# A change to a kernel

A Trainium2 kernel in raw Bass. Each change is traced through the code before it is run; then its result is given, and at the end why.

## The inputs

From the reference program:

~~~python
D_MODEL = 1024
BATCH = 1
SEQ = 256
DEPTH = 1
N_MEM = 256
A_HEADS = 8
A_HEAD_DIM = 64
A_WIDTH = A_HEADS * A_HEAD_DIM
IDX_HEADS = 8
IDX_DIM = 64
TOPK_MAX = 256
Q_BLOCK = 128
CONV_WIDTH = 512
CONV_K = 3
X_HEADS = 4
X_HEAD_DIM = D_MODEL // X_HEADS
D_FF = 2816
ROPE_THETA = 10000.0
EPS = 1e-6
SPLITS = (A_WIDTH, A_HEAD_DIM, A_HEAD_DIM, IDX_HEADS * IDX_DIM, IDX_DIM, IDX_HEADS,
          CONV_WIDTH, CONV_WIDTH, CONV_WIDTH, D_MODEL, D_MODEL)
IN_WIDTH = (A_WIDTH + 2 * A_HEAD_DIM + IDX_HEADS * IDX_DIM + IDX_DIM + IDX_HEADS
            + 3 * CONV_WIDTH + 2 * D_MODEL)
DEPTH_2 = 2
N_A_LAYERS = DEPTH_2 // 2
N_B_LAYERS = DEPTH_2 - N_A_LAYERS
HEAD_DIM = 64
RWKV_HEADS = D_MODEL // HEAD_DIM
D_DECAY_LORA = max(32, int(round(1.8 * D_MODEL ** 0.5 / 32)) * 32)
D_AAA_LORA = max(32, int(round(1.8 * D_MODEL ** 0.5 / 32)) * 32)
D_MV_LORA = max(32, int(round(1.3 * D_MODEL ** 0.5 / 32)) * 32)
GN_EPS = 64e-5
N_Q_HEADS = D_MODEL // HEAD_DIM
def setup_inputs(seed=0):
    out = dict(first_inputs(seed))
    for name, value in second_inputs(seed + 1).items():
        if name != "x":
            out[name + "_2"] = value
    return out
def setup_inputs(seed=0):
    import zlib
    import numpy as np
    out = dict(_drawn_inputs(seed))
    spreads = {}
    factors = {'ffn2_post_g': 3.524,
     'ln_mix_2': 4.888,
     'ln_mlp_2': 3.497,
     'a_w1_2': 8.0,
     'a_w2_2': 8.0,
     'a_a1_2': 4.767,
     'a_a2_2': 4.774,
     'a_gn_g_2': 30.122,
     'a_gn_b_2': 31.937,
     'kv_norm_2': 8.0,
     'k_gain_2': 8.0,
     'b_q_gain_2': 8.0,
     'b_sinks_2': 200.0}
    for name, (base, spread) in spreads.items():
        noise = np.random.default_rng([zlib.crc32(name.encode()), seed]).standard_normal(out[name].shape)
        drawn = base * np.exp(spread * noise) if base else spread * noise
        out[name] = __import__('jax').numpy.asarray(drawn.astype(out[name].dtype))
    for name, factor in factors.items():
        out[name] = (out[name] * factor).astype(out[name].dtype)
    return out
~~~

## The kernel

This version passes the check below. Parts that the changes do not touch are left out, as marked.

~~~python
from contextlib import ExitStack
import numpy as np
import concourse.bass as bass
from concourse import mybir
F32 = mybir.dt.float32
F32R = mybir.dt.float32r
U8 = mybir.dt.uint8
ALU = mybir.AluOpType
ACT = mybir.ActivationFunctionType
AX = mybir.AxisListType.X
P = 128
SEQ = 256
# ... lines 13 to 17 left out
HD = 64
# ... lines 19 to 32 left out
DECAY = float(np.exp(-0.5))
# ... lines 34 to 46 left out
for _n, _w in (("ident", 128), ("cos", 64), ("sin", 64), ("causal", 384), ("invalid", 384), ("dist", 384), ("tri", 129),
               ("ends", 2), ("upper", 512), ("pair", 128), ("ident64", 64)):
# ... lines 49 to 51 left out
LEVELS = 5
HALF = P // 2
def shape_constants():
    c = np.zeros((P, N_CONST), np.float32)
    def put(name, a):
        at, w = CONSTS[name]
        c[:, at:at + w] = a.reshape(P, w)
    i = np.arange(P)
    eye = np.eye(P, dtype=np.float32)
    put("ident", eye)
    inv = np.float32(10000.0) ** (-np.arange(0, HD, 2, dtype=np.float32) / np.float32(HD))
    ang = np.arange(SEQ, dtype=np.float32)[:, None] * inv[None, :]
    put("cos", np.cos(ang).reshape(NT, P, 32).transpose(1, 0, 2).astype(np.float32))
    put("sin", np.sin(ang).reshape(NT, P, 32).transpose(1, 0, 2).astype(np.float32))
    q = np.concatenate([np.repeat(i[:, None], P, 1), np.repeat(i[:, None] + P, SEQ, 1)], 1)
    k = np.concatenate([np.arange(P), np.arange(SEQ)])[None, :]
    put("causal", (k <= q).astype(np.float32))
    put("invalid", np.where(k <= q, 0.0, NONCAUSAL).astype(np.float32))
    dist = q - k
    put("dist", np.where((dist >= 0) & (dist < P), dist, BIG).astype(np.float32))
    s, t = i[:, None], i[None, :]
    before = np.arange(-1, P)[None, :]
# ... lines 74 to 80 stand in the diff
    lev = np.zeros((P, 2, LEVELS + 1, HALF), np.float32)
    for n in range(LEVELS + 1):
        b = 2 ** n
        same = r // (2 * b) == q // (2 * b)
        lev[:, 0, n], lev[:, 1, n] = same & (r // b < q // b), same & (r // b > q // b)
# ... lines 86 to 89 left out
    def one(self, sem=None):
        sem = self.results if sem is None else sem
        if isinstance(sem, Later):
            sem = sem.sem
        self.reached[sem.name] = self.reached.get(sem.name, 0) + 1
        self.last = (sem, self.reached[sem.name])
        return sem, 1
class Later:
    def __init__(self, sem, before):
        self.sem, self.before = sem, before
# ... lines 100 to 107 left out
    def add(self, src, slot=None, parts=None, width=512):
        c = len(self.src)
        slot = self.next if slot is None else slot % SPLIT_SLOTS
# ... lines 111 to 123 left out
def build(nc, a, out):
    with ExitStack() as ctx:
# ... lines 126 to 129 left out
        def sem(name):
            return ctx.enter_context(nc.semaphore(name))
# ... lines 132 to 146 left out
        levels = sb("levels", [P, 2, LEVELS + 1, HALF], U8)
# ... lines 148 to 152 left out
        acc = ps("acc", [P, NT, D])
        gp = ps("gp", [P, NT, 512])
# ... lines 155 to 158 left out
        ident = const("ident")
# ... lines 160 to 186 left out
        def split_hi_one(A, c, loaded, loaded_n, used_n, r, s, parts=None, n=512):
# ... lines 188 to 193 left out
            for n, (j, at, row) in enumerate(parts):
# ... lines 195 to 201 left out
        def split_lo_one(V, c, r, s, parts=None, n=512):
# ... lines 203 to 206 left out
            for n, (j, at, row) in enumerate(parts):
# ... lines 208 to 225 left out
        class Product:
            def __init__(self, w, kts, blocks, gain=None):
                self.blocks, self.kts, self.first = blocks, kts, []
                for c0, n in blocks:
                    self.first.append(len(plan.src))
                    for k in range(0, kts, 2):
                        parts = None if gain is None else [(j, slice(0, n), gain + k + j) for j in range(2)]
# ... lines 233 to 306 left out
        class ToColumns:
            turned, hi, done, done_plain = sem("turned"), sem("cols_hi"), sem("cols_done"), sem("plain_cols_done")
# ... lines 309 to 319 left out
            def pe_token(self, T, t, src, ready):
                T.e.wait_ge(*ready)
                for g in range(2):
# ... lines 323 to 325 left out
                    for k in range(4):
                        mm = T.e.transpose(tp[:, g, k * P:(k + 1) * P], src(t)[:, (4 * g + k) * P:(4 * g + k + 1) * P], ident)
                    mm.then_inc(*T.one(self.turned))
            def act_token(self, A, t, *targets):
                for k in range(self.kts):
                    A.e.wait_ge(self.turned, self.turned0 + 2 * t + k // 4 + 1)
# ... lines 332 to 345 left out
            def pe_wide(self, T, t, g, bank, src, ready):
                T.e.wait_ge(*ready)
                for k in range(4):
                    mm = T.e.transpose(bank[:, k * P:(k + 1) * P], src[:, (4 * g + k) * P:(4 * g + k + 1) * P], ident)
                mm.then_inc(*T.one(self.turned))
            def wide(self, x, t, g):
                return x[:, 4 * g:4 * g + 4, t * P:(t + 1) * P]
            def act_wide(self, A, t, g, bank, x):
                A.e.wait_ge(self.turned, self.turned0 + 2 * t + g + 1)
# ... lines 355 to 363 left out
            def pe_group(self, T, n, src):
                if n >= 2:
                    T.e.wait_ge(*self.done_at(2 * (n - 1)))
                for j in range(2):
                    for t in range(NT):
                        at = (2 * j + t) * P
                        mm = T.e.transpose(tp[:, n % 2, at:at + P], src(2 * n + j, t), ident)
                mm.then_inc(*T.one(self.turned))
# ... lines 372 to 376 left out
            def act_group(self, A, n, x, gain=None):
                A.e.wait_ge(self.turned, self.turned0 + n + 1)
# ... lines 379 to 391 left out
            def act_plain(self, A, x, gain):
                for k in range(self.kts):
                    A.e.wait_ge(self.turned, self.turned0 + k // 2 + 1)
# ... lines 395 to 397 left out
        class PreNorm:
            scaled = sem("norm_scaled")
            def __init__(self, gain, scratch, x, deferred=False, second=None):
                self.rms, self.turn = Rms(), ToColumns(plain=x is None, by_token=deferred, sets=1 if second is None else 2)
                self.gain, self.scratch, self.x, self.deferred = gain, scratch, x, deferred
                self.targets = [(x, gain)] + ([] if second is None else [second])
# ... lines 404 to 486 left out
        class FeedForward:
# ... lines 488 to 569 left out
            def act_middle_token(self, A, i, t):
                if self.gated:
                    A.e.activation(self.silu[:, t, 0:256], gp[:, t, 0:256], ACT.Silu, scale=self.norm.st[:, t:t + 1]).then_inc(self.acted, 1)
                else:
                    A.e.activation(self.silu[:, t, :], gp[:, t, :], ACT.Relu, scale=self.norm.st[:, t:t + 1]).then_inc(self.acted, 1)
# ... lines 575 to 746 left out
            def act_out_token(self, A, t):
                (hi, lo), turned = self.tail_at(t)
                A.e.wait_ge(self.tail_turned, self.tail0 + t + 1)
                A.e.activation(hi, turned, ACT.Copy).then_inc(self.tail_hi, 1)
            def dve_out_token(self, V, t):
                (hi, lo), turned = self.tail_at(t)
                V.e.wait_ge(self.tail_hi, self.tail0 + t + 1)
                V.e.tensor_tensor(lo, turned, hi.bitcast(F32), ALU.subtract).then_inc(self.tail_cols, 1)
# ... lines 755 to 804 left out
        class SetUp:
            def sp(self, sp):
                sp.dma_start(ident, a["consts"][:, 0:P]).then_inc(consts_loaded, 16)
# ... lines 808 to 821 left out
            def sp_rest(self, sp):
                sp.dma_start(consts[:, P:N_CONST], a["consts"][:, P:N_CONST]).then_inc(levels_loaded, 16)
                sp.dma_start(flat(0, 0, 2 * (LEVELS + 1) * HALF), a["levels"]).then_inc(levels_loaded, 16)
            def pe(self, T):
# ... lines 826 to 828 left out
                T.e.transpose(gp[:, 0, 0:n], gain_rows[0][0:n, :], ident[0:n, 0:n]).then_inc(*T.one(gains_turned))
                T.e.transpose(gp[:, 0, n:n + 48], gain_rows[1][0:48, :], ident[0:48, 0:48]).then_inc(*T.one(gains_turned))
            def act(self, A):
                A.e.wait_ge(gains_turned, 2)
                n = GAIN_SPLIT
                A.e.activation(gains[:, 0:n], gp[:, 0, 0:n], ACT.Copy).then_inc(*A.one(gains_ready))
                A.e.activation(gains[:, GAINS["mu"]:GAINS["mu"] + 48], gp[:, 0, n:n + 48], ACT.Copy).then_inc(*A.one(gains_ready))
# ... lines 836 to 839 left out
            def dve_levels(self, V):
                V.e.wait_ge(levels_loaded, 32)
                V.e.tensor_copy(levels[:, :, :, :].rearrange("p a l s -> p (a l s)"), flat(0, 0, 2 * (LEVELS + 1) * HALF)).then_inc(*V.one())
# ... lines 843 to 854 left out
        class Mix:
            BLOCKS = [(512, 512), (1024, 200), (0, 512), (GATE_C, 512), (CONV_IN, 512), (GATE_B, 512),
                      (G_A, 512), (G_A + 512, 512), (G_B, 512), (G_B + 512, 512)]
            def __init__(self):
# ... lines 859 to 868 left out
                self.taken, self.roped, self.turned, self.columns = sem(n + "taken"), sem(n + "roped"), sem(n + "turned"), sem(n + "columns")
# ... lines 870 to 921 left out
            def pe_rows_turn(self, T, bank, slot, at):
# ... lines 923 to 925 left out
                mm.then_inc(*T.one(self.turned))
            def pe_keys_turn(self, T, n, bank, slot, at):
# ... lines 928 to 930 left out
                mm.then_inc(*T.one(self.turned))
# ... lines 932 to 1082 left out
            def act_turned(self, A, n, bank, dst):
                A.e.wait_ge(self.turned, n)
# ... lines 1085 to 1273 left out
            def dve_o_rows(self, V, t):
# ... lines 1275 to 1280 left out
                V.e.tensor_tensor(by_head(self.o_row[t]), by_head(self.side(t)), s.unsqueeze(2).to_broadcast([P, A_HEADS, HD]), ALU.mult).then_inc(*V.one(self.normed))
# ... lines 1282 to 1303 left out
            def dve(self, V):
# ... lines 1305 to 1379 left out
                self.dve_gate_a(V, 1, self.ya1, lambda t: gp[:, t, :])
# ... lines 1381 to 1388 left out
        class MemoryAttention:
            def __init__(self):
# ... lines 1391 to 1398 left out
                self.taken, self.turned, self.columns = Later(mix.taken, 18), Later(mix.turned, 6), Later(mix.columns, 6)
# ... lines 1400 to 1408 left out
            def gp_bank(self, t):
                return gp[:, t, :]
# ... lines 1411 to 1435 left out
            def pe_turn(self, T, n, slot, free):
                T.e.wait_ge(*free)
                for j in range(2):
                    for t in range(NT):
                        k = 2 * (n % 4) + j
                        mm = T.e.transpose(tp[:, n % 2, (2 * j + t) * P:(2 * j + t + 1) * P], rows(slot)[:, t, k * P:(k + 1) * P], ident)
                mm.then_inc(*T.one(self.turned))
            def pe_logits(self, T, n):
                t, g = self.ORDER[n]
                for e in range(2):
                    head = 2 * g + e
                    for j in range(2):
                        mm = T.e.matmul(gp[:, n % 2, e * SEQ:(e + 1) * SEQ], self.q_cols[:, 2 * head + j, t * P:(t + 1) * P],
                                        self.k_cols[:, 2 * head + j, :], start=j == 0, stop=j == 1)
                mm.then_inc(*T.one(self.logit))
            def pe_probs(self, T, head):
# ... lines 1452 to 1454 left out
                for c in range(2):
                    for t in range(NT):
                        mm = T.e.transpose(tp[:, head % 2, (2 * c + t) * P:(2 * c + t + 1) * P], self.probs[:, t, head, c * P:(c + 1) * P], ident)
                mm.then_inc(*T.one(self.p_turned))
            def pe_values(self, T, head):
# ... lines 1460 to 1463 left out
                for j in range(2):
                    for c in range(2):
                        mm = T.e.matmul(gp[:, head % 2, j * SEQ:(j + 1) * SEQ], rows(3)[:, c, head * XHD + j * P:head * XHD + (j + 1) * P],
# ... lines 1467 to 1533 left out
            def act_turn(self, A, n):
                A.e.wait_ge(*stage(self.turned, n + 1))
                x, k = (self.k_cols if n < 4 else self.q_cols), 2 * (n % 4)
                A.e.activation(x[:, k:k + 2, :].rearrange("p k s -> p (k s)"), tp[:, n % 2, :], ACT.Copy).then_inc(*A.one(self.columns))
            def act_exp(self, A, n):
                t, g = self.ORDER[n]
                A.e.wait_ge(*stage(self.maxed, n + 1))
                for e in range(2):
                    head = 2 * g + e
                    at = 4 * t + head
                    A.e.activation(self.probs[:, t, head, :], gp[:, n % 2, e * SEQ:(e + 1) * SEQ], ACT.Exp, scale=XHD ** -0.5,
# ... lines 1545 to 1548 left out
            def act_o(self, A, head):
                A.e.wait_ge(*stage(self.o, head + 1))
                A.e.activation(XA[0][:, 2 * head:2 * head + 2, :].rearrange("p k s -> p (k s)"), gp[:, head % 2, :], ACT.Copy).then_inc(*A.one(self.o_hi))
# ... lines 1552 to 1628 left out
            def dve_max(self, V, n):
# ... lines 1630 to 1632 left out
                V.e.tensor_reduce(m, gp[:, n % 2, :].rearrange("p (h m) -> p h m", h=2), AX, ALU.max, negate=True).then_inc(*V.one())
                V.e.wait_ge(*V.last)
                V.e.tensor_scalar(m, m, XHD ** -0.5, None, ALU.mult).then_inc(*V.one(self.maxed))
            def dve_normed(self, V, n):
# ... lines 1637 to 1641 left out
                V.e.tensor_tensor(p, p, s.unsqueeze(2).to_broadcast([P, 2, SEQ]), ALU.mult).then_inc(*V.one(self.normed))
            def dve_o(self, V, head):
                V.e.wait_ge(*stage(self.o_hi, head + 1))
                at = slice(2 * head, 2 * head + 2)
                hi = XA[0][:, at, :].rearrange("p k s -> p (k s)").bitcast(F32)
                V.e.tensor_tensor(XA[1][:, at, :].rearrange("p k s -> p (k s)"), gp[:, head % 2, :], hi, ALU.subtract).then_inc(*V.one(self.o_done))
# ... lines 1648 to 1692 left out
        class TimeMix:
            R, K, V, W, A, G = range(6)
            GROUPS = R_HEADS // 4
            def __init__(self):
# ... lines 1697 to 1711 left out
                self.prev, self.prev_exp, self.rows_ready, self.turned = sem(n + "prev"), sem(n + "prev_exp"), sem(n + "rows_ready"), sem(n + "turned")
                self.cols, self.pairs, self.masked, self.a_mat = sem(n + "cols"), sem(n + "pairs"), sem(n + "masked"), sem(n + "a_mat")
                self.identity, self.first_x, self.first_y = sem(n + "identity"), sem(n + "first_x"), sem(n + "first_y")
                self.z, self.z_done = [sem(f"{n}z{x}") for x in range(2)], [sem(f"{n}z_done{x}") for x in range(2)]
# ... lines 1716 to 1722 stand in the diff
                self.taken = Later(mix.taken, 30)
                self.h_cols, self.xx, self.xs, self.xs_low = cols(0), cols(1), cols(7), cols(6)
                self.wa = flat(2, 0, 1024).rearrange("p (k n) -> p k n", k=KT)
                self.wa_mu = flat(5, 0, 1024).rearrange("p (k n) -> p k n", k=KT)
# ... lines 1727 to 1741 left out
                self.fm = [[place[:, 1024 * s:1024 * (s + 1)].rearrange("p (j a s) -> p j a s", j=2, a=4) for s in range(2)]
                           for place in (arena[1][:, :], xb[1])]
                self.mt = [place.rearrange("p (m a s) -> p m a s", m=4, a=4) for place in (arena[0][:, :], xb[0])]
                front = mid_f[1]
                self.x_inv = [by_head(flat(3, 0, 256)), by_head(front[:, 0:256])]
                self.y_inv = [by_head(flat(3, 256, 256)), by_head(front[:, 256:512])]
                self.z_buf = [by_head(gain_b[1][:, 512:768]), by_head(front[:, 512:768])]
                self.rhs_buf = [by_head(gain_b[1][:, 0:256]), by_head(flat(3, 1024, 256))]
                self.u_buf = [by_head(gain_b[1][:, 256:512]), by_head(flat(3, 1792, 256))]
# ... lines 1751 to 1802 left out
            def bank(self, q):
                if q == 1:
                    return lambda t: acc[:, t, 0:512]
                return lambda t: (tp if q in (3, 5) else gp)[:, t, :]
# ... lines 1807 to 1810 left out
            def part(self, x, t, g):
# ... lines 1812 to 1814 left out
            def dve_h_cols(self, V, g):
                at = GAINS["ln_mix"] + 4 * g
                V.e.wait_ge(*stage(self.h_turned, g + 1))
                V.e.tensor_tensor(self.part(self.h_cols, 0, g), self.turned_part(g), gains[:, at:at + 4].unsqueeze(2).to_broadcast([P, 4, P]),
# ... lines 1819 to 1826 left out
            def dve_mix_part(self, V, t, g):
                ks, at = slice(4 * g, 4 * g + 4), t * P
# ... lines 1829 to 1840 left out
            def dve_lo_part(self, V, t, g):
                V.e.wait_ge(self.mixed_hi, 2 * t + g + 1)
                V.e.tensor_tensor(self.part(XA[1], t, g), self.part(self.xs, t, g), self.part(XA[0], t, g).bitcast(F32), ALU.subtract).then_inc(*V.one(self.mixed_lo))
            def act_hi_part(self, A, t, g):
                A.e.wait_ge(self.mixed, 2 * t + g + 1)
                A.e.activation(self.part(XA[0], t, g), self.part(self.xs, t, g), ACT.Copy).then_inc(*A.one(self.mixed_hi))
# ... lines 1847 to 1857 left out
            def dve_fold(self, V):
                V.e.wait_ge(self.lora1_loaded, 64)
                for e, n in enumerate((self.W, self.A)):
                    at = GAINS["mu"] + 8 * n
                    V.e.tensor_tensor(self.wa_mu[:, :, 64 * e:64 * e + 64], self.wa[:, :, 64 * e:64 * e + 64],
                                      gains[:, at:at + 8].unsqueeze(2).to_broadcast([P, KT, 64]), ALU.mult).then_inc(*V.one(self.mixed if e else None))
# ... lines 1864 to 1915 left out
            def act_diag(self, A, t):
                A.e.wait_ge(self.pre.rms.ready, NT * self.pre.rms.n + t + 1)
                A.e.activation(self.scaled_ident[:, t, :], ident, ACT.Copy, scale=self.pre.rms.st[:, t:t + 1]).then_inc(*A.one(self.diag))
# ... lines 1919 to 1931 left out
            def pe_r_token(self, T, t, g):
                r = self.prods[0]
                T.e.wait_ge(self.mixed_lo, 2 * t + g + 1)
                for m in range(2 * g, 2 * g + 2):
                    c = r.first[0] + m
                    T.e.wait_ge(lo_done, c + 1)
                    for j in range(2):
                        k = 2 * m + j
                        mm = product(T.e, gp[:, t, :], XA, k, t, plan.split[c], j, 0, 512, k == 0, k == KT - 1)
                    if t == NT - 1:
                        mm.then_inc(chunk_used, 1)
            def pe_wa(self, T):
                T.e.wait_ge(self.lora1_loaded, 64)
                T.e.wait_ge(self.mixed, self.MADE_WA)
                for n, (w, x) in enumerate(((self.wa, self.h_cols), (self.wa_mu, self.xx))):
# ... lines 1947 to 1995 left out
            def pe_rows(self, T):
# ... lines 1997 to 2019 left out
                self.pe_sum(T, 0, lambda b: gp[:, b, :], const("tri")[:, 0:P], self.prev)
# ... lines 2021 to 2023 left out
                self.pe_sum(T, 1, lambda b: gp[:, b, :], const("tri")[:, 0:P], self.prev)
# ... lines 2025 to 2030 left out
            def dve_kk_raw(self, V, b):
# ... lines 2032 to 2034 left out
                V.e.tensor_tensor(self.kk_part(7, b), self.kk_part(5, b), gain_b[1][:, b * 512:(b + 1) * 512].unsqueeze(1).to_broadcast([P, NT, 512]),
# ... lines 2036 to 2042 left out
            def dve_kk_rows(self, V, b):
                V.e.wait_ge(self.kk_rstd, b + 1)
                x = self.by_row_head(self.kk_part(7, b))
                s = self.kk_stat(b).rearrange("p (t h) -> p t h", t=NT).unsqueeze(3).to_broadcast([P, NT, 8, HD])
# ... lines 2047 to 2083 left out
            def pool_rows(self, G):
                for b in range(2):
                    G.e.wait_ge(self.kk_ss, b + 1)
                    s = self.kk_stat(b)
                    G.e.tensor_tensor(s, s, half[:, 0:1].to_broadcast([P, 16]), ALU.pow).then_inc(*G.one(self.kk_rstd))
# ... lines 2089 to 2099 left out
            def act_prev(self, A, t):
                A.e.wait_ge(self.prev, t + 1)
                A.e.activation(rows(0)[:, t, :], gp[:, :, :].rearrange("p b n -> p (b n)"), ACT.Exp).then_inc(*A.one(self.prev_exp))
# ... lines 2103 to 2124 left out
                self.act_decays(A, 1)
                self.take_v_token(A, 0)
                self.act_prev(A, 1)
                A.e.wait_ge(*A.last)
                A.e.activation(self.decay_end, self.decay_end, ACT.Exp).then_inc(*A.one(self.decay_ready))
# ... lines 2130 to 2137 stand in the diff
                at = (4 * g + m) * HD
                return rows(slot)[:, t, at:at + HD]
            def pair_rows(self, slot, t, g, j):
                at = (2 * g + j) * P
                return rows(slot)[:, t, at:at + P]
            def pe_columns(self, T, u):
                s, i, t, g = self.place(u)
                if i:
                    T.e.wait_ge(self.z_done[s], LEVELS * i)
                    T.e.wait_ge(self.rhs_done, u - 1)
                else:
# ... lines 2149 to 2159 stand in the diff
                T.e.wait_ge(self.cols, 2 * (u + 1))
                if i:
                    T.e.wait_ge(self.y_done, u - 1)
                    T.e.wait_ge(self.state_done, min(u - 1, self.GROUPS))
                for j in range(2):
                    for a in range(2):
                        for e in range(2):
                            part = slice(e * HD, (e + 1) * HD)
                            mm = T.e.matmul(self.stream_banks(s)[2 * j + e][:, 256 * a:256 * a + 256], fm[part, j, 2 + a, :],
                                            fm[part, j, 0:2, :].rearrange("p a s -> p (a s)"), start=True, stop=True)
                            if a:
                                mm.then_inc(*T.one(self.pairs))
            def pe_a_mat(self, T, u):
                s, i, t, g = self.place(u)
# ... lines 2174 to 2183 stand in the diff
                s, i, t, g = self.place(u)
                if n == 0:
                    T.e.wait_ge(self.masked, 4 * u + 4)
# ... lines 2187 to 2194 stand in the diff
                if n == 0:
                    T.e.wait_ge(self.first_y, 2 * (u + 1))
# ... lines 2197 to 2208 stand in the diff
                if t:
                    T.e.wait_ge(self.state_done, u - self.GROUPS + 1)
                for j in range(2):
                    if t:
                        T.e.matmul(tp[:, s, j * P:(j + 1) * P], self.fm[i % 2][s][:, j, 0, :], self.s_buf[:, 2 * g + j, :], start=True, stop=True)
                    for m in (2 * j, 2 * j + 1):
                        mm = T.e.matmul(tp[:, s, m * HD:(m + 1) * HD], self.mt[s][:, m, 2, :], self.head_rows(6, t, g, m), start=t == 0, stop=True,
                                        skip_group_check=t > 0)
                mm.then_inc(*T.one(self.rhs))
            def pe_u_first(self, T, u):
                s, i, t, g = self.place(u)
# ... lines 2220 to 2238 stand in the diff
                T.e.wait_ge(self.u_done, 2 * u + 2)
                if t == 0:
                    for j in range(2):
                        dst = acc[:, s, j * P:(j + 1) * P]
                        T.e.matmul(dst, self.pair_rows(5, t, g, j), self.pair_rows(6, t, g, j), start=True, stop=False)
                        mm = T.e.matmul(dst, self.pair_rows(2, t, g, j), self.u_buf[s][:, 2 * j:2 * j + 2, :].rearrange("p m d -> p (m d)"),
                                        start=False, stop=True)
                    mm.then_inc(*T.one(self.state))
                for j in range(2):
                    if t:
                        T.e.matmul(acc[:, s, 512 + j * P:512 + (j + 1) * P], self.fm[i % 2][s][:, j, 1, :], self.s_buf[:, 2 * g + j, :], start=True, stop=True)
                    for m in (2 * j, 2 * j + 1):
                        dst = acc[:, s, 512 + m * HD:512 + (m + 1) * HD]
                        T.e.matmul(dst, self.mt[s][:, m, 3, :], self.head_rows(6, t, g, m), start=t == 0, stop=False, skip_group_check=t > 0)
                        mm = T.e.matmul(dst, self.mt[s][:, m, 1, :], self.u_buf[s][:, m, :], start=False, stop=True, skip_group_check=t > 0)
                mm.then_inc(*T.one(self.y))
            def spare_bank(self, n):
                return gp[:, 0, :] if n == 0 else tp[:, 0, :]
            def late_bank(self, n):
                return gp[:, 1, :] if n == 0 else tp[:, 1, :]
# ... lines 2259 to 2319 left out
            def act_columns(self, A, u):
# ... lines 2321 to 2323 left out
                for j in range(2):
                    A.e.wait_ge(self.turned, 2 * u + j + 1)
                    A.e.activation(self.fm[i % 2][s][:, j].rearrange("p a s -> p (a s)"), self.stream_banks(s)[2 + j], ACT.Copy).then_inc(*A.one(self.cols))
            def act_identity(self, A, u):
# ... lines 2328 to 2330 left out
                for dst in (self.y_inv[s], self.x_inv[s]):
                    A.e.activation(dst, const("ident64").unsqueeze(1).to_broadcast([P, 4, HALF]), ACT.Copy).then_inc(*A.one(self.identity))
            def act_z(self, A, u, n):
                s = u % 2
                A.e.wait_ge(self.z[s], LEVELS * (u // 2) + n + 1)
                A.e.activation(self.z_buf[s].rearrange("p m d -> p (m d)"), gp[:, s, 0:256], ACT.Copy).then_inc(*A.one(self.z_done[s]))
# ... lines 2337 to 2339 left out
            def act_u(self, A, u, c):
                s, at = u % 2, slice(c * HALF, (c + 1) * HALF)
                A.e.wait_ge(self.u, 2 * u + c + 1)
                A.e.activation(self.u_buf[s][at].rearrange("p m d -> p (m d)"), acc[at, s, 0:256], ACT.Copy).then_inc(*A.one(self.u_done))
# ... lines 2344 to 2386 left out
            def four(self, mask):
                return mask.unsqueeze(1).to_broadcast([P, 4, HALF])
            def dve_masks(self, V, u):
                s = u % 2
                for m in range(4):
                    V.e.wait_ge(self.pairs, 4 * u + m + 1)
                    V.e.tensor_tensor(self.mt[s][:, m].rearrange("p a s -> p (a s)"), self.stream_banks(s)[m], const("upper"), ALU.mult).then_inc(*V.one(self.masked))
            def dve_first(self, V, u):
                s = u % 2
                V.e.wait_ge(self.identity, 2 * (u + 1))
                V.e.wait_ge(self.a_mat, u + 1)
                for e in range(2):
# ... lines 2399 to 2408 stand in the diff
                    V.e.wait_ge(self.x[s], (LEVELS - 1) * i + n + 1)
                    V.e.copy_predicated(self.x_inv[s], self.four(levels[:, 1, n + 1, :]),
                                        acc[:, s, 512:768].rearrange("p (m s) -> p m s", m=4)).then_inc(*V.one(self.x_done[s]))
                V.e.wait_ge(self.inv_y[s], LEVELS * i + n + 1)
                V.e.copy_predicated(self.y_inv[s], self.four(levels[:, 0, n + 1, :]),
                                    acc[:, s, 0:256].rearrange("p (m s) -> p m s", m=4)).then_inc(*V.one(self.inv_y_done[s]))
# ... lines 2415 to 2422 stand in the diff
                    V.e.wait_ge(self.state, u + 1)
                    V.e.wait_ge(self.decay_ready, 1)
                    for j in range(2):
                        c = 2 * g + j
                        V.e.scalar_tensor_tensor(self.s_buf[:, c, :], acc[:, s, j * P:(j + 1) * P], self.decay_end[:, c:c + 1], const("pair"),
# ... lines 2428 to 2528 left out
            def gn_stat(self, s, n, by_head=False):
                t, h0, h1 = self.PARTS[n]
                s = s[:, 16 * t + h0:16 * t + h1]
                return s.unsqueeze(2).to_broadcast([P, h1 - h0, HD]) if by_head else s
            def act_gn(self, A, n):
                A.e.wait_ge(self.centred, n + 1)
                if n:
                    A.e.wait_ge(self.turned, 2 * self.UNITS)
# ... lines 2537 to 2566 left out
            def dve_bonus(self, V, t):
                hd = lambda x: x.rearrange("p (h d) -> p h d", d=HD)
                if t:
                    V.e.wait_ge(self.turned, 2 * self.UNITS)
                else:
                    V.e.wait_ge(self.y_done, self.GROUPS)
                w = self.bonus_w[:, 16 * t:16 * t + 16].unsqueeze(2).to_broadcast([P, 16, HD])
# ... lines 2574 to 2588 left out
            def pool_gn(self, G, n):
# ... lines 2590 to 2592 left out
                G.e.tensor_tensor(s, s, half[:, 0:1].to_broadcast([P, h1 - h0]), ALU.pow).then_inc(*G.one(self.gn_rstd))
# ... lines 2594 to 2610 left out
        class WindowAttention:
# ... lines 2612 to 2616 left out
            def __init__(self):
# ... lines 2618 to 2623 left out
                for m in range(2):
                    plan.add(self.kv_src(m), parts=[(j, slice(256 * i, 256 * i + 256), self.GKV + 4 * m + 2 * j + i) for j in range(2) for i in range(2)])
# ... lines 2626 to 2657 left out
            def add_q(self, b):
                for m in range(KT // 2):
                    plan.add(two_rows(a["b_wq_2"][0], 2 * m, 512 * b, 512), parts=[(j, slice(0, 512), self.GN + 2 * m + j) for j in range(2)])
# ... lines 2661 to 2676 left out
            def bank(self, n):
                return (gp[:, 0, :], gp[:, 1, :], tp[:, 0, :], tp[:, 1, :])[n]
            def q_bank(self, u):
                return acc[:, u % 2, (u // 2) * 512:(u // 2 + 1) * 512]
            def entry_bank(self, t, g):
                return tp[:, g, :] if t == 0 else gp[:, g, :]
# ... lines 2683 to 2696 left out
            def pool(self, G):
                self.rms.pool(G)
                for n, s in ((1, self.ss_q[:, 0:8]), (2, self.ss_q[:, 8:16]), (3, self.ss_k), (4, self.ss_q[:, 16:24]), (5, self.ss_q[:, 24:32])):
                    G.e.wait_ge(self.ss, n)
                    G.e.tensor_tensor(s, s, half[:, 0:1].to_broadcast([P, s.shape[1]]), ALU.pow).then_inc(*G.one(self.rstd))
# ... lines 2702 to 2714 left out
            def pe_kv(self, T, t):
                for m in range(2):
                    c = self.kv_first + m
                    T.e.wait_ge(lo_done, c + 1)
                    for j in range(2):
                        for i in range(2):
                            k = 4 * m + 2 * j + i
                            mm = product(T.e, gp[:, t, 0:256], XA, k, t, plan.split[c], j, 256 * i, 256, k == 0, k == KT - 1)
                    if t == NT - 1:
                        mm.then_inc(chunk_used, 1)
            def pe_turn_q(self, T, u, free):
                T.e.wait_ge(*stage(*free))
                T.e.wait_ge(self.q_rows, u + 1)
                for k in range(4):
                    mm = T.e.transpose(self.turn_bank(u)[:, k * P:(k + 1) * P], self.q_row[u % 2][:, k * P:(k + 1) * P], ident)
                mm.then_inc(*T.one(self.q_turned))
            def pe_logits(self, T, u, frees):
# ... lines 2732 to 2734 left out
                for i, heads in enumerate(self.PAIRS):
                    T.e.wait_ge(*stage(*frees[i]))
                    for j, head in enumerate(heads):
                        part = slice((head % 2) * HD, (head % 2 + 1) * HD)
                        mm = T.e.matmul(self.logit_bank(u, i)[:, j * keys:(j + 1) * keys], self.q_cols[u][part, head // 2, :],
                                        self.k_cols[part, kv, 0:keys], start=True, stop=True)
                    mm.then_inc(*T.one(self.logit))
            def pe_turn_p(self, T, u, frees):
                for n, (g, c) in enumerate(self.p_groups(u)):
                    T.e.wait_ge(*stage(self.exped, 9 * u + 4 * (g + 1)))
                    T.e.wait_ge(*stage(*frees[n]))
                    for j in range(4):
                        mm = T.e.transpose(self.p_bank(u, n)[:, j * P:(j + 1) * P], self.logits[u][:, 4 * g + j, c * P:(c + 1) * P], ident)
# ... lines 2748 to 2829 left out
            def act_take_kv(self, A):
                A.e.wait_ge(chunk_used, self.kv_first + 2)
                for t in range(NT):
                    A.e.activation(self.kv_rows[:, t, :], gp[:, t, 0:256], ACT.Copy, scale=self.rstd_at(t)).then_inc(*A.one(self.kv_taken))
# ... lines 2834 to 2902 left out
            def dve_q_rows(self, V, u):
# ... lines 2904 to 2906 left out
                V.e.scalar_tensor_tensor(self.by_head(self.q_row[u % 2]), self.by_head(self.q_bank(u)), self.rstd_at(u % 2),
                                         self.ss_q[:, 8 * u:8 * u + 8].unsqueeze(2).to_broadcast([P, 8, HD]), ALU.mult, ALU.mult).then_inc(*V.one(self.q_rows))
# ... lines 2909 to 2916 left out
            def dve_k_rows(self, V):
                V.e.wait_ge(self.rstd, self.SS_K)
                for t in range(NT):
                    k = self.by_head(self.kv_rows[:, t, 0:P])
                    V.e.wait_ge(*V.last)
                    V.e.tensor_tensor(k, k, self.ss_k[:, 2 * t:2 * t + 2].unsqueeze(2).to_broadcast([P, 2, HD]), ALU.mult).then_inc(*V.one())
                    V.e.wait_ge(*V.last)
                    for c in range(2):
                        V.e.tensor_tensor(self.k_twice[:, t, :, c, :], k, self.k_gain.unsqueeze(1).to_broadcast([P, 2, HD]), ALU.mult).then_inc(*V.one(self.k_rows if c else None))
# ... lines 2926 to 3135 left out
def kernel(**inputs):
# ... lines 3137 to 3139 left out
    consts, levels = shape_constants()
# ... lines 3141 to 3147 left out
~~~

## The check

Each version is built for the chip and then run in the instruction-level simulator with its race detector on. The run must end, and the outputs must be finite and agree with the reference within bounds. A version can fail by a data race, a semaphore race, a deadlock, NaN or inf, wrong values, a read of memory that it has not written, or a refusal by the build. The simulator fills memory that was never written with NaN and refuses most reads of bytes that still belong to an earlier tile.

## Change 1, to the kernel above

~~~diff
--- before.py
+++ after.py
@@ -74,7 +74,8 @@
     put("tri", -DECAY * ((s <= before).astype(np.float32) - (s < P // 2).astype(np.float32)))
     put("ends", -DECAY * np.stack([(i >= P // 2), (i < P // 2)], 1).astype(np.float32))
     strict, full = (s < t).astype(np.float32), (s <= t).astype(np.float32)
-    put("upper", np.stack([strict, full, strict, full], 1).astype(np.float32))
+    turned = np.roll(strict, HALF, 1)
+    put("upper", np.stack([turned, full, turned, full], 1).astype(np.float32))
     put("pair", (s // HALF == t // HALF).astype(np.float32))
     r, q = (i % HALF)[:, None], np.arange(HALF)[None, :]
     put("ident64", (r == q).astype(np.float32))
@@ -1716,7 +1717,7 @@
                 self.x, self.x_done = [sem(f"{n}x{x}") for x in range(2)], [sem(f"{n}x_done{x}") for x in range(2)]
                 self.inv_y, self.inv_y_done = [sem(f"{n}inv_y{x}") for x in range(2)], [sem(f"{n}inv_y_done{x}") for x in range(2)]
                 self.rhs, self.rhs_done, self.u, self.u_done = sem(n + "rhs"), sem(n + "rhs_done"), sem(n + "u"), sem(n + "u_done")
-                self.carry, self.carry_done = sem(n + "carry"), sem(n + "carry_done")
+                self.carry, self.carry_done, self.half_turned = sem(n + "carry"), sem(n + "carry_done"), sem(n + "half_turned")
                 self.y, self.y_done, self.state, self.state_done = sem(n + "y"), sem(n + "y_done"), sem(n + "state"), sem(n + "state_done")
                 self.g2_loaded, self.gate, self.centred, self.var = sem(n + "g2_loaded"), sem(n + "gate"), sem(n + "centred"), sem(n + "var")
                 self.gn_rstd, self.bonus, self.y_rows, self.squared = sem(n + "gn_rstd"), sem(n + "bonus"), sem(n + "y_rows"), sem(n + "squared")
@@ -2130,8 +2131,9 @@
             UNITS = 2 * GROUPS
             def place(self, u):
                 return u % 2, u // 2, u // self.GROUPS, u % self.GROUPS
-            def halves(self):
-                return [(m, slice(c * HALF, (c + 1) * HALF)) for m in range(4) for c in range(2)]
+            def crossed(self):
+                first, second = slice(0, HALF), slice(HALF, P)
+                return (first, second), (second, first)
             def stream_banks(self, s):
                 return acc[:, s, 0:512], acc[:, s, 512:1024], gp[:, s, :], tp[:, s, :]
             def head_rows(self, slot, t, g, m):
@@ -2149,11 +2151,15 @@
                     T.e.wait_ge(self.prev_exp, NT)
                     T.e.wait_ge(*stage(self.taken, 11 + s))
                 T.e.wait_ge(self.rows_ready, t + 1)
+                def half_turn(j, at, there):
+                    return T.e.transpose(self.stream_banks(s)[2 + j][:, there], self.pair_rows(7, t, g, j)[at, :], ident[at, at])
                 for j in range(2):
-                    bank = self.stream_banks(s)[2 + j]
-                    for n, slot in enumerate((7, 4, 2, 5)):
-                        mm = T.e.transpose(bank[:, n * P:(n + 1) * P], self.pair_rows(slot, t, g, j), ident)
-                    mm.then_inc(*T.one(self.turned))
+                    half_turn(j, *self.crossed()[j]).then_inc(*T.one(self.half_turned))
+                for j in range(2):
+                    for n, slot in enumerate((4, 2, 5), 1):
+                        T.e.transpose(self.stream_banks(s)[2 + j][:, n * P:(n + 1) * P], self.pair_rows(slot, t, g, j), ident)
+                    T.e.wait_ge(self.half_turned, 2 * u + j + 1)
+                    half_turn(j, *self.crossed()[1 - j]).then_inc(*T.one(self.turned))
             def pe_pairs(self, T, u):
                 s, i, t, g = self.place(u)
                 fm = self.fm[i % 2][s]
@@ -2174,10 +2180,10 @@
                 fm = self.fm[i % 2][s]
                 T.e.wait_ge(self.masked, 4 * u + 2)
                 for j in range(2):
-                    for c in range(2):
+                    for at, there in self.crossed():
                         for e in range(2):
-                            part, at = slice(e * HD, (e + 1) * HD), slice(c * HALF, (c + 1) * HALF)
-                            mm = T.e.matmul(acc[at, s, e * 512 + j * HALF:e * 512 + (j + 1) * HALF], fm[part, j, 0, at], fm[part, j, 2, at],
+                            part = slice(e * HD, (e + 1) * HD)
+                            mm = T.e.matmul(acc[at, s, e * 512 + j * HALF:e * 512 + (j + 1) * HALF], fm[part, j, 0, there], fm[part, j, 2, at],
                                             start=True, stop=True)
                 mm.then_inc(*T.one(self.a_mat))
             def pe_z(self, T, u, n):
@@ -2187,8 +2193,9 @@
                     T.e.wait_ge(self.first_x, 2 * (u + 1))
                 else:
                     T.e.wait_ge(self.x_done[s], (LEVELS - 1) * i + n)
-                for m, at in self.halves():
-                    mm = T.e.matmul(gp[at, s, m * HALF:(m + 1) * HALF], self.mt[s][at, m, 0, at], self.x_inv[s][at, m, :], start=True, stop=True)
+                for m in range(4):
+                    for at, there in self.crossed():
+                        mm = T.e.matmul(gp[there, s, m * HALF:(m + 1) * HALF], self.mt[s][at, m, 0, there], self.x_inv[s][at, m, :], start=True, stop=True)
                 mm.then_inc(*T.one(self.z[s]))
             def pe_xy(self, T, u, n):
                 s, i, t, g = self.place(u)
@@ -2197,12 +2204,15 @@
                 else:
                     T.e.wait_ge(self.inv_y_done[s], LEVELS * i + n)
                 T.e.wait_ge(self.z_done[s], LEVELS * i + n + 1)
-                if n < LEVELS - 1:
-                    for m, at in self.halves():
-                        mm = T.e.matmul(acc[at, s, 512 + m * HALF:512 + (m + 1) * HALF], self.y_inv[s][at, m, :], self.z_buf[s][at, m, :], start=True, stop=True)
-                    mm.then_inc(*T.one(self.x[s]))
-                for m, at in self.halves():
-                    mm = T.e.matmul(acc[at, s, m * HALF:(m + 1) * HALF], self.z_buf[s][at, m, :], self.y_inv[s][at, m, :], start=True, stop=True)
+                for m in range(4):
+                    at_m = slice(m * HALF, (m + 1) * HALF)
+                    if n < LEVELS - 1:
+                        for at, there in self.crossed():
+                            mm = T.e.matmul(acc[at, s, 512:1024][:, at_m], self.y_inv[s][there, m, :], self.z_buf[s][there, m, :], start=True, stop=True)
+                        if m == 3:
+                            mm.then_inc(*T.one(self.x[s]))
+                    for at, there in self.crossed():
+                        mm = T.e.matmul(acc[there, s, 0:512][:, at_m], self.z_buf[s][there, m, :], self.y_inv[s][there, m, :], start=True, stop=True)
                 mm.then_inc(*T.one(self.inv_y[s]))
             def pe_rhs(self, T, u):
                 s, i, t, g = self.place(u)
@@ -2220,19 +2230,19 @@
                 T.e.wait_ge(self.inv_y_done[s], LEVELS * (i + 1))
                 T.e.wait_ge(self.rhs_done, u + 1)
                 for m in range(4):
-                    mm = T.e.matmul(acc[0:HALF, s, m * HD:(m + 1) * HD], self.y_inv[s][0:HALF, m, :], self.rhs_buf[s][0:HALF, m, :], start=True, stop=True)
+                    mm = T.e.matmul(acc[0:HALF, s, m * HD:(m + 1) * HD], self.y_inv[s][HALF:P, m, :], self.rhs_buf[s][HALF:P, m, :], start=True, stop=True)
                 mm.then_inc(*T.one(self.u))
             def pe_carry(self, T, u):
                 s = u % 2
                 T.e.wait_ge(self.u_done, 2 * u + 1)
                 for m in range(4):
-                    mm = T.e.matmul(acc[HALF:P, s, 512 + m * HD:512 + (m + 1) * HD], self.mt[s][0:HALF, m, 0, HALF:P], self.u_buf[s][0:HALF, m, :], start=True, stop=True)
+                    mm = T.e.matmul(acc[0:HALF, s, 512 + m * HD:512 + (m + 1) * HD], self.mt[s][0:HALF, m, 0, 0:HALF], self.u_buf[s][0:HALF, m, :], start=True, stop=True)
                 mm.then_inc(*T.one(self.carry))
             def pe_u_second(self, T, u):
                 s = u % 2
                 T.e.wait_ge(self.carry_done, u + 1)
                 for m in range(4):
-                    mm = T.e.matmul(acc[HALF:P, s, m * HD:(m + 1) * HD], self.y_inv[s][HALF:P, m, :], self.rhs_buf[s][HALF:P, m, :], start=True, stop=True)
+                    mm = T.e.matmul(acc[HALF:P, s, m * HD:(m + 1) * HD], self.y_inv[s][0:HALF, m, :], self.rhs_buf[s][0:HALF, m, :], start=True, stop=True)
                 mm.then_inc(*T.one(self.u))
             def pe_y(self, T, u):
                 s, i, t, g = self.place(u)
@@ -2399,10 +2409,9 @@
                     src = acc[:, s, e * 512:e * 512 + 2 * HALF].rearrange("p (j d) -> p j d", j=2)
                     V.e.copy_predicated(self.x_inv[s][:, e::2, :], levels[:, 1, 0, :].unsqueeze(1).to_broadcast([P, 2, HALF]), src).then_inc(*V.one(self.first_x))
                 V.e.wait_ge(self.masked, 4 * u + 4)
-                for c in range(2):
-                    at = slice(c * HALF, (c + 1) * HALF)
-                    V.e.copy_predicated(self.y_inv[s][at], levels[at, 0, 0, :].unsqueeze(1).to_broadcast([HALF, 4, HALF]),
-                                        self.mt[s][at, :, 0, at]).then_inc(*V.one(self.first_y))
+                for at, there in self.crossed():
+                    V.e.copy_predicated(self.y_inv[s][there], levels[at, 0, 0, :].unsqueeze(1).to_broadcast([HALF, 4, HALF]),
+                                        self.mt[s][at, :, 0, there]).then_inc(*V.one(self.first_y))
             def dve_xy(self, V, u, n):
                 s, i = u % 2, u // 2
                 if n < LEVELS - 1:
@@ -2415,8 +2424,8 @@
             def dve_carry(self, V, u):
                 s = u % 2
                 V.e.wait_ge(self.carry, u + 1)
-                r = self.rhs_buf[s][HALF:P].rearrange("p m d -> p (m d)")
-                V.e.tensor_tensor(r, r, acc[HALF:P, s, 512:768], ALU.add).then_inc(*V.one(self.carry_done))
+                r = self.rhs_buf[s][0:HALF].rearrange("p m d -> p (m d)")
+                V.e.tensor_tensor(r, r, acc[0:HALF, s, 512:768], ALU.add).then_inc(*V.one(self.carry_done))
             def dve_state(self, V, u):
                 s, i, t, g = self.place(u)
                 if t == 0:
~~~

### Trace

1. Hunks in order.
- `upper`: blocks 0 and 2 become `turned = np.roll(strict, HALF, 1)`, width still 512.
- One new semaphore, `half_turned`.
- `halves` goes; `crossed` gives (first, second), (second, first).
- `pe_columns`: slot 7 is transposed in two 64-row halves into swapped columns of banks `gp[:, s]` and `tp[:, s]`, with a PE self-wait.
- `pe_a_mat`: stationary columns become `there`.
- `pe_z`: output on partitions `there` of `gp`.
- `pe_xy`: X and Y matmuls interleaved per m, operands on `there`; the `x` increment sits at m == 3.
- `pe_u_first`, `pe_carry`, `pe_u_second`: partition halves swapped.
- `dve_first`: `y_inv[there]` is filled from `mt[at, :, 0, there]`.
- `dve_carry`: rows 0:64.

2. Mask. `turned[s, c] = strict[s, (c-64) % 128]`, so column 0 carries token 64, column 63 token 127, column 64 token 0. The stack is still [128, 4, 128] = 512 columns. Blocks 0 and 2 of `mt` are the products whose moving operand is `fm[..., 0, :]` (slot 7); blocks 1 and 3 use slot 4. Does slot 7 get the same order? `half_turn(j, at, there)` puts rows `at` in columns `there`: tokens 0..63 in columns 64..127 and tokens 64..127 in columns 0..63. For j=0 the first call is `crossed()[0]` and the later one `crossed()[1]`; for j=1 it is the reverse. Each bank gets all 128 columns in the order of the mask.

3. Legality of the half transpose. Input [64, 128] at partition 0 or 64, identity `ident[at, at]` at the same partitions and itself a 64×64 identity, output [128, 64] fp32. The row tile starts at 0 or 64 and the output at partition 0. The slot comes from `pair_rows(7, ...)[at, :]`, behind the unchanged `rows_ready` wait.

4. Row tiles in one bank. The Trainium skill's PSUM page says TensorE writes from different row tiles into one bank and quadrant collide. Unit 0: half j=0 uses rows 0-63 into `gp[:, 0]`, half j=1 uses rows 64-127 into `tp[:, 0]`, so the banks differ. Three full-height transposes follow in `gp`; these use every row group, so they are no independent row tile beside a half. Then `wait_ge(self.half_turned, 1)`, and rows 64-127 write `gp`. The earlier rows 0-63 write into that bank has completed. For j=1 the wait is 2 before rows 0-63 write `tp`. Unit 1 waits 3 and 4, unit 15 (if GROUPS is 4, units end at 7: 15 and 16 there) follows the same 2u+j+1, two increments per unit. Correction: with 16 heads GROUPS = 4 and UNITS = 8, so the last unit is 7 and its waits are 15 and 16. The increments precede the waits in the same queue, so no cycle arises. These transposes accumulate nothing, hence the cleared written-bits do no harm.

5. Readers of those banks. `act_columns` waits `turned` 2u+j+1; that increment is on the last half transpose of bank j. The matmul page states that matmuls complete in program order, so all four blocks have landed. PE goes on in `tp` while ACT reads `gp`: different banks. The count is still 2 per unit, so `2 * self.UNITS` elsewhere still holds. Reuse of the banks is guarded by `z_done` and `rhs_done` for i > 0 and by `prev_exp` and `taken` for i = 0; new halves come after these.

6. `pe_a_mat`. For at=first, `fm[part, j, 0, 64:128]` holds slot-7 tokens 0..63, `fm[part, j, 2, 0:64]` slot-2 tokens 0..63; output on partitions 0:64. This is the old matrix in the old place. e=0 is row tile 0 in bank `acc[s, 0:512]`, e=1 row tile 64 in the next bank: one row tile per bank. The pairs written there earlier were read under `masked >= 4u+2`, which covers m = 0 and 1, the two acc banks. X thus stays in token order.

7. `dve_first`. For at=first: mask `levels[0:64]`, data `mt[0:64, :, 0, 64:128]` (rows tokens 0..63, columns tokens 0..63), destination `y_inv[64:128]`. So Y lies in swapped order. The level mask uses `i % HALF`, equal in both halves, and `ident64` likewise, so the swap does not alter either. Is the operand set legal? The two SBUF inputs start in the same quadrant, which the Vector page asks for; only the output starts elsewhere. The Trainium skill does not say that an output must share the input's start partition. ACT's identity write to all of `y_inv` is awaited by `identity >= 2(u+1)`, and each half is written once.

8. `pe_z`. at=first: K rows 0:64 of `mt[..., 64:128]` against `x_inv[0:64]`, tokens 0..63, output on partitions 64:128. at=second: rows 64:128, columns 0:64, output on 0:64. Row tile 0 always writes quadrants 2-3 and row tile 64 always 0-1, for m = 0, 1, 2, 3 alike, so no two row tiles meet in a quadrant. `act_z` copies all 128 partitions to `z_buf`, swapped like Y.

9. `pe_xy`. X: `y_inv[there]` against `z_buf[there]`, tokens `at`, output on `at`, matching `x_inv`. Row tile 64 writes quadrants 0-1 of bank 1, row tile 0 quadrants 2-3. Y: `z_buf[there]` against `y_inv[there]`, output on `there`, matching `y_inv`; row tile equals column half in bank 0. The shapes `acc[at, s, 512:1024][:, at_m]` are [64, 64].
Could the early `x` signal let DVE collide? At m=3 the X matmuls are all issued, and complete in order before the increment; DVE reads bank 1 and writes `x_inv`, while the remaining two Y matmuls write bank 0 and read only `z_buf` and `y_inv`. `y_inv` is written only after `inv_y`. At n = 4 there is no X and no `x` increment, hence 4 per unit, matching `(LEVELS - 1) * i`. Bank 0 rewrites are held by `inv_y_done`; bank 1 rewrites by `x_done` in `pe_z`. For n = 0, `first_x` in `pe_z` covers a_mat's banks.

10. `pe_rhs` is unedited, but its rows change. `fm[..., 0, :]` and `mt[:, m, 2, :]` are both in swapped columns, so the two terms add on the same rows: tokens 64..127 on 0:64, tokens 0..63 on 64:128. The copy to `rhs_buf` is left out; it is taken as unchanged.

11. Solve. `pe_u_first`: `y_inv[64:128]` and `rhs_buf[64:128]` are first tokens, output 0:64, then `u_buf[0:64]`. `pe_carry`: `mt[0:64, m, 0, 0:64]` is source first tokens, target second tokens; output 0:64 of bank 1. `dve_carry` adds it to `rhs_buf[0:64]`, the second tokens; both operands are on 0:64. `pe_u_second`: `y_inv[0:64]` and that rhs, output 64:128. `u_buf` ends in token order, as `pe_y` needs with `mt[:, m, 1, :]`, `mt[:, m, 3, :]` and the state rows.
Collisions: u_first is row tile 64 onto quadrants 0-1 after `inv_y_done`, u_second row tile 0 onto 2-3 after the same. Carry follows `u_done >= 2u+1`, its bank idle since `x_done`; `pe_y` follows `u_done >= 2u+2`, which follows `carry_done`.

12. Remaining. `halves` has no use left in the printed code; left-out lines cannot be checked. One semaphore is added against the 256 on the core, of which some are reserved; the total is not printed. Other uses of `const("upper")` are not seen.

13. Weighing. Mask, columns, X, Y, z, rhs and carry agree in one consistent order, and no semaphore count shifts. The riskiest new access is the second half transpose into a bank already written by the other row tile; `T.e.wait_ge(self.half_turned, 2 * u + j + 1)` closes it. What remains is the cross-partition `copy_predicated` and the unseen semaphore total. A pass is expected.

Verdict before the run: it passes the check (chance of passing: 85 in 100).

### Result

The version passed the check. It also gave the right result on a Trainium2 chip.

## Why change 1 passed

A near version failed with a data race:

~~~text
PsumBankConflict: PSUM bank conflict (core 0): PE WRITE(gp) and the earlier PE WRITE(gp) both use PSUM bank 4, partitions 0-31, and nothing orders them: the earlier instruction is PE instruction #3375 and engine PE is only synchronized with PE instructions through #3374. PSUM collision: two Tensor Engine matmuls from different row tiles (stationary operands at SBUF partitions 0 and 64, tiling mode 64x128) write the same PSUM bank quadrant (partitions 0-127 and 0-127) without ordering. The PE array runs different row tiles of one tiling mode concurrently; on trn2 this is NRT error 1004 (PSUM_COLLISION) at 4 or more fp32 columns per matmul and silently wrong sums at 1-2 columns.
[cut]
~~~

From that version to this one:

~~~diff
--- before.py
+++ after.py
@@ -1718,5 +1718,5 @@
                 self.inv_y, self.inv_y_done = [sem(f"{n}inv_y{x}") for x in range(2)], [sem(f"{n}inv_y_done{x}") for x in range(2)]
                 self.rhs, self.rhs_done, self.u, self.u_done = sem(n + "rhs"), sem(n + "rhs_done"), sem(n + "u"), sem(n + "u_done")
-                self.carry, self.carry_done = sem(n + "carry"), sem(n + "carry_done")
+                self.carry, self.carry_done, self.half_turned = sem(n + "carry"), sem(n + "carry_done"), sem(n + "half_turned")
                 self.y, self.y_done, self.state, self.state_done = sem(n + "y"), sem(n + "y_done"), sem(n + "state"), sem(n + "state_done")
                 self.g2_loaded, self.gate, self.centred, self.var = sem(n + "g2_loaded"), sem(n + "gate"), sem(n + "centred"), sem(n + "var")
@@ -2155,8 +2155,9 @@
                     return T.e.transpose(self.stream_banks(s)[2 + j][:, there], self.pair_rows(7, t, g, j)[at, :], ident[at, at])
                 for j in range(2):
-                    half_turn(j, *self.crossed()[j])
+                    half_turn(j, *self.crossed()[j]).then_inc(*T.one(self.half_turned))
                 for j in range(2):
                     for n, slot in enumerate((4, 2, 5), 1):
                         T.e.transpose(self.stream_banks(s)[2 + j][:, n * P:(n + 1) * P], self.pair_rows(slot, t, g, j), ident)
+                    T.e.wait_ge(self.half_turned, 2 * u + j + 1)
                     half_turn(j, *self.crossed()[1 - j]).then_inc(*T.one(self.turned))
             def pe_pairs(self, T, u):
~~~

The place that could break is slot 7's transpose in `pe_columns`. It is now two half transposes per bank, one with its stationary operand at partition 0 and one at partition 64, each writing all 128 partitions of the same bank: `gp[:, s, :]` for j=0, `tp[:, s, :]` for j=1. `T.e.wait_ge(self.half_turned, 2 * u + j + 1)` keeps it right. It holds the second half until the first half into that bank has completed; unit 0 waits for 1 and 2, unit 7 for 15 and 16.

The near version has neither that wait nor the `half_turned` increments. Its message names two PE writes to `gp`, bank 4, "stationary operands at SBUF partitions 0 and 64, tiling mode 64x128", that nothing orders. This is the j=0 pair, with three full-height transposes between the two halves: `half_turn` writes `gp` only for j=0, the message gives partitions 0-127 for both writes, and the repair orders only the two halves of a bank. The rule is in the message, and the PSUM page also says that two row tiles of one tiling mode must not write one bank and quadrant together.

The two first halves need no order between them, since they write different banks. In `pe_z` and `pe_xy`, `crossed()` ties each row tile to its own output quadrants; in `pe_a_mat` each row tile (`e`) has its own bank. The swapped order agrees from mask to `u_buf`.

The trace in hindsight. The forecast was right. Step 4 decided it: it names the two row tiles in one bank and closes them with the `half_turned` wait, values 1 and 2 for unit 0, 15 and 16 for unit 7. Its "unit 15" was corrected inside the step. Its remark that the full-height transposes "use every row group, so they are no independent row tile beside a half" did not carry the closure, and the near run shows that such transposes order nothing for the checker.

The result settles step 7's doubt over `copy_predicated` writing `y_inv[there]` from inputs at `at`, and step 12's over the semaphore total. Step 10 rested on the left-out copy to `rhs_buf`, step 12 on unseen uses of `halves` and `const("upper")`.

To carry over. When a full-height transpose or matmul is split into row halves, check whether both halves write the same PSUM bank and quadrants; if they do, look for a semaphore wait on the first half's completion or an explicit drain before the second, because program order on the Tensor Engine and full-height transposes in between did not count.
